# A change to a kernel

A Trainium2 kernel in Tile. Each change is traced through the code before it is run; then its result is given, and at the end why.

## The inputs

From the reference program:

~~~python
D_MODEL = 1024
BATCH = 1
SEQ = 1024
DEPTH = 2
DEC_BATCH = 8
DEC_SEQ = 4
PAST_LEN = 8192
PAGE_SIZE = 128
D_INNER = 2 * D_MODEL
LRU_BLOCK = 128
LRU_HEADS = D_INNER // LRU_BLOCK
LRU_CONV_W = 4
LRU_C = 8.0
CCM_CONV_W = 31
N_LRU = (DEPTH + 1) // 2
N_CCM = DEPTH // 2
RMS_EPS = 1e-6
LN_EPS = 1e-5
kernel_name = 'hawk_conformer_hybrid_step'
_first_inputs = setup_inputs
_narrow_inputs = setup_inputs
~~~

The reference program's inputs, by name, type and shape:

~~~text
x_prompt: float32 [1, 1024, 1024]
x_sample: float32 [8, 4, 1024]
state_lru_conv: float32 [1, 8, 3, 2048]
state_lru_h: float32 [1, 8, 2048]
state_ccm_conv: float32 [1, 8, 30, 2048]
norm_g: float32 [2, 1024]
final_norm_g: float32 [1024]
lru_w_in: float32 [1, 1024, 4096]
lru_conv_w: float32 [1, 4, 2048]
lru_conv_b: float32 [1, 2048]
lru_w_a: float32 [1, 16, 128, 128]
lru_b_a: float32 [1, 2048]
lru_w_i: float32 [1, 16, 128, 128]
lru_b_i: float32 [1, 2048]
lru_lam: float32 [1, 2048]
lru_w_out: float32 [1, 2048, 1024]
ccm_w_in: float32 [1, 1024, 6144]
ccm_b_in: float32 [1, 6144]
ccm_dw_w: float32 [1, 31, 2048]
ccm_dw_b: float32 [1, 2048]
ccm_ln_g: float32 [1, 2048]
ccm_ln_b: float32 [1, 2048]
ccm_w_out: float32 [1, 2048, 1024]
ccm_b_out: float32 [1, 1024]
~~~

## The kernel

This version passes the check below. Parts that the changes do not touch are left out, as marked.

~~~python
import numpy as np
import concourse.bacc as bacc
import concourse.bass as bass
import concourse.tile as tile
from concourse import mybir
from concourse.bass_utils import run_bass_kernel_spmd
F = mybir.dt.float32
FR = mybir.dt.float32r
AF = mybir.ActivationFunctionType
OP = mybir.AluOpType
AX = mybir.AxisListType
D = 1024
DI = 2048
NP = 1024
NB, NS = 8, 4
NT = NP + NB * NS
C = 352
NCH = NT // C
KD, KI = D // 128, DI // 128
W0, W1 = 4, 31
SLOT = 1088
NSLOT = 42
NQUICK = 2
NSMALL = 9
NPRE = 30
PRE0 = 8
MM = 9
PER = 29.0
NSH = 4
NSPILL = 12
GRP = (3, 2, 1, 0)
SQD = ()
TLS = True
M0 = (0,5,8,9,9)
SHL = 10.0
PRED = 2
GLU = 3.0
SUB = (0, 128, 224)
RMS_EPS, LN_EPS = 1e-6, 1e-5
_W = [("norm_g", 2 * KD), ("final_g", KD), ("conv_w", KI * W0), ("conv_b", KI), ("b_a", KI), ("b_i", KI),
      ("lam", KI), ("b_in", 3 * KI), ("dw_b", KI), ("ln_g", KI), ("ln_b", KI), ("b_out", KD)]
_S = [("h0", KI * NB), ("hist0", KI * NB * (W0 - 1))]
_L = [("dw_w", KI * W1)]
def _offsets(parts):
    off, n = {}, 0
    for name, w in parts:
        off[name] = n
        n += w
    return off, n
OFF, PAR = _offsets(_W)
OFF_S, PAR_S = _offsets(_S)
def build(tc, xT, par_d, ps_d, pl_d, win0, wg, wout0, win1, wout1, hist1, hist1n,
# ... lines 53 to 57 left out
    with ctx:
        cp = ctx.enter_context(tc.tile_pool(name="consts", bufs=1))
        gp = ctx.enter_context(tc.tile_pool(name="small", bufs=NSMALL))
        qp = ctx.enter_context(tc.tile_pool(name="quick", bufs=NQUICK))
        sl = ctx.enter_context(tc.tile_pool(name="slots", bufs=NSLOT))
        pp = ctx.enter_context(tc.tile_pool(name="psum", bufs=4, space=bass.MemoryType.PSUM))
        px = {}
        def psum_pool(name, bufs):
            if "ctx" in px:
                px.pop("ctx").close()
            px["ctx"] = ExitStack()
            px["pool"] = px["ctx"].enter_context(tc.tile_pool(
                name=name, bufs=bufs, space=bass.MemoryType.PSUM, reuse_waits="tile"))
        psum_pool("aux", 4)
        dr = ctx.enter_context(tc.tile_pool(name="scratch", bufs=1, space=bass.MemoryType.DRAM))
        def slot(dt=F, name="s", n=SLOT):
            return sl.tile([128, SLOT], dt, tag="s", name=name)[:, :n]
        def quick(name, n=SLOT):
            return qp.tile([128, SLOT], F, tag="q", name=name)[:, :n]
        def small(dt=F, name="g", n=C):
            return gp.tile([128, C], dt, tag="g", name=name)[:, :n]
        def bank(name="mm"):
            return pp.tile([128, 512], F, tag="mm", name=name)
        def aux(name):
            return px["pool"].tile([128, 512], F, tag="aux", name=name)
        def bank2(name):
            return px["pool"].tile([128, 1024], F, tag="cv", name=name)
        def cs(c):
            return slice(c * C, c * C + C)
        ev = []
        def at(t, fn, *a):
            ev.append((t, len(ev), fn, a))
        def flush():
            for _, _, fn, a in sorted(ev, key=lambda e: e[:2]):
                fn(*a)
            ev.clear()
        par = cp.tile([128, PAR], F, name="par")
        ident = cp.tile([128, 128], F, name="ident")
        ones = cp.tile([128, 1], F, name="ones")
        avg = cp.tile([128, 128], F, name="avg")
        c8 = cp.tile([128, 2, KI], F, name="c8")
        st_conv = cp.tile([128, KI, (NB + 1) * (W0 - 1)], F, name="st_conv")
        st_h = cp.tile([128, KI, NB + 1], F, name="st_h")
        sm = cp.tile([128, 64], F, name="sm")
        x1d = dr.tile([KD, 128, NT], F, name="x1d")
        zd = dr.tile([KI, 128, NT], F, name="zd")
        od = dr.tile([KI, 128, NT], F, name="od")
        ones_r = cp.tile([1, 128], FR, name="ones_r")
        nss = cp.tile([128, NB * NS], F, name="nss")
        wld = dr.tile([NPRE, 128, D], F, name="wld")
        lay = {}
        def P(name, i, n=1):
            if name in OFF_S:
                return lay[0][:, OFF_S[name] + i:OFF_S[name] + i + n]
            if name == "dw_w":
                return lay[1][:, i:i + n]
            return par[:, OFF[name] + i:OFF[name] + i + n]
        seq = []
        B = {}
# ... lines 117 to 119 left out
        def w_load(n):
            while state["load"] <= n and state["load"] < len(seq):
                i = state["load"]
                raws[i] = slot(name=f"wraw{i}_", n=1024)
                sp.dma_start(raws[i], seq[i])
                if i in early:
                    lows[i] = slot(name=f"wlow{i}_", n=1024)
                    sp.dma_start(lows[i], wld[early[i]])
                state["load"] += 1
        def w_conv(n, split=False):
            while state["conv"] <= n and state["conv"] < len(seq):
                i = state["conv"]
# ... lines 132 to 142 left out
        def w_use(n, ahead=1):
            w_conv(n + ahead)
            w_load(n + ahead + 1)
            return hls[n]
        def mm(ps, terms):
            n = len(terms)
            for i, (wh, wl, ah, al) in enumerate(terms):
                pe.matmul(ps, wh, ah, start=(i == 0), stop=False)
                pe.matmul(ps, wh, al, start=False, stop=False)
                pe.matmul(ps, wl, ah, start=False, stop=(i == n - 1))
        def in_terms(w, hn, c):
            h, l = w
            return [(h[:, k * 128:k * 128 + 128], l[:, k * 128:k * 128 + 128],
                     hn[k][0][:, cs(c)], hn[k][1][:, cs(c)]) for k in range(KD)]
        def rstd(accs, dim, eps, i):
            st = aux("st")
            for s, o in enumerate(SUB):
                for q, a in enumerate(accs):
                    pe.matmul(st[:, s:s + 1], a[:, o:o + 128], ones, start=(q == 0), stop=(q == len(accs) - 1))
            v, y, u = (sm[:, 12 * i + 3 * q:12 * i + 3 * q + 3] for q in range(3))
            dve.tensor_scalar(v, st[:, 0:3], 1.0 / dim, eps, op0=OP.mult, op1=OP.add)
            return newton(v, y, u)
        def newton(v, y, u):
            act.activation(u, v, AF.Sqrt)
            dve.reciprocal(y, u)
            dve.tensor_mul(u, y, y)
            dve.tensor_mul(u, u, v)
            dve.tensor_scalar(u, u, -0.5, 1.5, op0=OP.mult, op1=OP.add)
            dve.tensor_mul(y, y, u)
            return y
        def bcast(y, out):
            for s, o in enumerate(SUB):
                pe.transpose(out[:, o:o + 128], y[:, s:s + 1].to_broadcast([128, 128]), ident)
        def sumsq(a, xs, first, add):
            if first:
                act.activation(a, xs, AF.Square)
            else:
                q = small(name="sq")
                act.activation(q, xs, AF.Square)
                add.tensor_add(a, a, q)
        x1 = []
        hn0, hn1 = [], []
        seq += [win0[0], win0[KI], win0[1], win0[KI + 1]]
        for s in range(2, KI - 1):
            seq += [win0[s], win0[KI + s]]
            if s == 3:
                seq += [wout0[0, 0], wout0[0, 1]]
            elif 4 <= s < KI - 2:
                seq.append(wout0[s // 2 - 1, s % 2])
        seq += [win0[KI - 1], wout0[6, 0], win0[2 * KI - 1], wout0[6, 1], wout0[7, 0], wout0[7, 1]]
        n0 = len(seq)
        order = []
        order += [(q, j) for j in range(5) for q in "gv"]
        zn = 0
        for j in range(5, KI):
            order += [("g", j), ("v", j)]
            if (j - 5) % 4 != 3:
                order.append(("z", zn))
                zn += 1
        order += [("z", j) for j in range(zn, KI)]
        order = [(q, (j + 4 * GRP[0]) % KI if q == "z" else j) for q, j in order]
        seq += [win1[{"g": KI, "v": 0, "z": 2 * KI}[q] + j] for q, j in order]
        for g in range(4):
            seq += [wout1[GRP[g], o] for o in range(4)]
        early.update((n0 + PRE0 + q, q) for q in range(NPRE))
        def pre_load(i):
            r = B["pre", i] = quick("pre", 1024)
            sp.dma_start(r, seq[i])
        def pre_low(i):
            r = B.pop(("pre", i))
            h = slot(FR, "preh", 1024)
            act.activation(h, r, AF.Copy)
            (dve if early[i] % PRED == PRED - 1 else pool).tensor_sub(r, r, h.bitcast(F))
            sp.dma_start(wld[early[i]], r)
        x1.extend(slot(name=f"x1_{k}", n=NT) for k in range(KD))
        pool.dma_start(par, par_d)
        for c in range(NCH):
            for k in range(KD):
                sp.dma_start(x1[k][:, cs(c)], xT[k][:, cs(c)])
            if c < 2:
                w_load(2 * c + 1)
            if c == 0:
                lay[0] = cp.tile([128, KI * W1 + KI], F, tag="lay", name="lay0")
        pool.dma_start(lay[0][:, :PAR_S], ps_d)
        pool.memset(ones, 1.0)
        pool.memset(avg, 1.0 / DI)
        act.activation(ones_r, avg[0:1, :], AF.Copy, scale=float(DI))
        pool.memset(ident, 0.0)
        pool.affine_select(ident, ident, pattern=[[-1, 128]], compare_op=OP.not_equal, fill=1.0,
                           base=0, channel_multiplier=1)
        hn0.extend((slot(FR, "hh", NT), slot(FR, "hl", NT)) for _ in range(KD))
        def rms_sum(c, i, add, k=None):
            if i < 2:
                B["acc", c, i] = small(name="acc")
            sumsq(B["acc", c, i % 2], x1[i if k is None else k][:, cs(c)], i < 2, add)
        def rms_stat(c):
            y = rstd([B.pop(("acc", c, 0)), B.pop(("acc", c, 1))], D, RMS_EPS, c)
            B["pb", c] = aux("pb")
            bcast(y, B["pb", c])
        def hn_mul(c, k, g0):
            t_ = B["hn", c, k] = small(name="hn")
            dve.scalar_tensor_tensor(t_, x1[k][:, cs(c)], P("norm_g", g0 + k), B["pb", c][:, :C],
                                     op0=OP.mult, op1=OP.mult)
        def hn_high(hn, c, k):
            act.activation(hn[k][0][:, cs(c)], B["hn", c, k], AF.Copy)
        def hn_low(hn, c, k, eng):
            eng.tensor_sub(hn[k][1][:, cs(c)], B.pop(("hn", c, k)), hn[k][0][:, cs(c)].bitcast(F))
        def ev_hn(t_, hn, c, g0, step):
            for k in range(KD):
                at(t_ + step * k, hn_mul, c, k, g0)
                at(t_ + step * k + 0.5, hn_high, hn, c, k)
                at(t_ + step * k + 2 * step + 0.1, hn_low, hn, c, k, dve if k % 2 else pool)
        for c, b in enumerate((3.0, 13.0, 23.0)):
            for k in range(KD):
                at(b + 0.45 * k, rms_sum, c, k, dve)
            at(b + 5.0, rms_stat, c)
            if c == 0:
                at(b + 5.1, w_conv, 0, True)
                at(b + 9.0, w_conv, 1, True)
            ev_hn(b + 7.2, hn0, c, 0, 0.6)
        def softplus():
            lam = P("lam", 0, KI)
            lt = small(name="lt")
            L_ = [lt[:, q * KI:q * KI + KI] for q in range(8)]
            act.activation(L_[0], lam, AF.Abs)
            act.activation(L_[1], L_[0], AF.Sigmoid, scale=-1.0)
            dve.tensor_scalar(L_[2], L_[1], -1.0, 2.0, op0=OP.mult, op1=OP.add)
            dve.reciprocal(L_[3], L_[2])
            dve.tensor_mul(L_[4], L_[1], L_[3])
            dve.tensor_mul(L_[5], L_[4], L_[4])
            dve.tensor_scalar(L_[6], L_[5], 2.0 / 17, 2.0 / 15, op0=OP.mult, op1=OP.add)
            for q in range(6, -1, -1):
                dve.tensor_mul(L_[6], L_[6], L_[5])
                dve.tensor_scalar(L_[6], L_[6], 2.0 / (2 * q + 1), None, op0=OP.add)
            dve.tensor_mul(L_[6], L_[6], L_[4])
            dve.tensor_scalar(L_[7], lam, -1.0, 0.0, op0=OP.mult, op1=OP.max)
            dve.tensor_add(L_[6], L_[6], L_[7])
            dve.tensor_scalar(c8[:, 0], L_[6], 8.0, None, op0=OP.mult)
            dve.tensor_scalar(c8[:, 1], L_[6], -8.0, None, op0=OP.mult)
        def sv(ap, n):
            return ap.rearrange("p (b t) -> p b t", t=n)
        def xb_unit(s, wi, c):
            w_ = w_use(wi)
            if c == 0:
                B["pad", s] = slot(name=f"pad{s}", n=NP + 3 + NB * 7)
                pad = B["pad", s]
                pool.memset(pad[:, 0:3], 0.0)
                pool.tensor_copy(sv(pad[:, NP + 3:], 7)[:, :, 0:3], sv(P("hist0", s * NB * 3, NB * 3), 3))
            ps = bank(f"xp{s}_{c}_")
            mm(ps[:, :C], in_terms(w_, hn0, c))
            B["ps", "x", s, c] = ps
        def xb_evac(s, c):
            pad, ps = B["pad", s], B.pop(("ps", "x", s, c))
            if c < NCH - 1:
                act.activation(pad[:, 3 + c * C:3 + c * C + C], ps[:, :C], AF.Copy)
            else:
                n = NP - c * C
                act.activation(pad[:, 3 + c * C:3 + NP], ps[:, :n], AF.Copy)
                act.activation(sv(pad[:, NP + 3:], 7)[:, :, 3:7], sv(ps[:, n:C], NS), AF.Copy)
        def conv0(s, k):
# ... lines 303 to 320 left out
            del B["pad", s], B["acc", s]
        def split(key, src, lo):
            h, l = slot(FR, f"{key[0]}h{key[1]}", NT), slot(FR, f"{key[0]}l{key[1]}", NT)
            act.activation(h, src, AF.Copy)
            lo.tensor_sub(l, src, h.bitcast(F))
            B[key] = (h, l)
        def xc_split(s):
            split(("xcs", s), B["xc", s], dve)
        def gate_w(s):
            r = small(name="graw", n=256)
            sp.dma_start(r, wg[s])
            h = small(FR, "gwh", 256)
            l = small(FR, "gwl", 256)
            act.activation(h, r, AF.Copy)
            pool.tensor_sub(l, r, h.bitcast(F))
            B["gw", s] = (h, l)
        def z_unit(s, wi, c):
            ps = bank(f"zp{s}_{c}_")
            mm(ps[:, :C], in_terms(w_use(wi), hn0, c))
            B["ps", "z", s, c] = ps
        def z_evac(s, c):
            ps = B.pop(("ps", "z", s, c))
            if c == 0:
                B["zs", s] = slot(name=f"zs{s}", n=NT)
            act.activation(B["zs", s][:, cs(c)], ps[:, :C], AF.Silu)
        def gate_unit(s, u):
            g, c = divmod(u, NCH)
            h, l = B["gw", s]
            xh, xl = B["xcs", s]
            ps = aux(f"gp{s}_{u}_")[:, :C]
            mm(ps, [(h[:, g * 128:g * 128 + 128], l[:, g * 128:g * 128 + 128], xh[:, cs(c)], xl[:, cs(c)])])
            if c == 0:
                B["ri"[g], s] = slot(name=f"{'ri'[g]}{s}", n=NT)
            act.activation(B["ri"[g], s][:, cs(c)], ps, AF.Sigmoid, bias=P("b_a" if g == 0 else "b_i", s))
            if u == 2 * NCH - 1:
                del B["gw", s], B["xcs", s]
        def chain(s, q):
            r, i = B["r", s], B["i", s]
            smp = slice(NP, NT, NS)
# ... lines 360 to 396 left out
            else:
                if s < KI - 1:
                    split(("gs", s), B["zs", s], pool)
                del B["zs", s], B["r", s], B["i", s]
        def out_unit(ws, k, c):
            ps = bank(f"op{ws[0][0]}_{k}_{c}_")
            terms = []
            for p, wi in ws:
                h, l = hls[wi]
                for kk in range(2):
                    o = kk * 512 + k % 4 * 128
                    gh, gl = B["gs", 2 * p + kk]
                    terms.append((h[:, o:o + 128], l[:, o:o + 128], gh[:, cs(c)], gl[:, cs(c)]))
            mm(ps[:, :C], terms)
            B["ps", "o", k, c] = ps
        def out_evac(k, c):
            ps = B.pop(("ps", "o", k, c))
            dve.tensor_add(x1[k][:, cs(c)], ps[:, :C], x1[k][:, cs(c)])
        UNIT = 3.585
        t = 16.5
        wi = 0
        def ev_in(f, g, s, c):
            nonlocal t
            at(t, f, s, wi, c)
            t += UNIT
            at(t, g, s, c)
        def ev_conv(s):
            for k in range(W0):
                at(t + 0.3 + 1.25 * k, conv0, s, k)
            at(t + 5.4, xc_split, s)
            at(t + 6, gate_w, s)
        def ev_xb(s):
            nonlocal wi
            for c in range(NCH):
                ev_in(xb_unit, xb_evac, s, c)
            wi += 1
            ev_conv(s)
        def ev_z(s):
            nonlocal wi
            for c in range(NCH):
                ev_in(z_unit, z_evac, s, c)
            wi += 1
        def ev_out(p, hf):
            nonlocal t, wi
            at(t, w_use, wi)
            for ob in range(4):
                for c in range(NCH):
                    at(t, out_unit, [(p, wi)], hf * 4 + ob, c)
                    t += UNIT / 4
                    at(t, out_evac, hf * 4 + ob, c)
            wi += 1
        def ev_gate(s):
            nonlocal t
            for u in range(2 * NCH):
                at(t, gate_unit, s, u)
                t += 0.45
            ds_ = (0.5, 1.6, 4.8, 6.6, 7.2, 8.4, 9.8) if s < KI - 1 else (0.5, 1.6, 4.8, 6.6, 7.2, 10.9, 11.0)
            for q, d in enumerate(ds_):
                at(t + d, chain, s, q)
        for c in range(NCH):
            if c < NCH - 1:
                for n, (f, g) in enumerate(((xb_unit, xb_evac), (z_unit, z_evac)) * 2):
                    wi = n
                    ev_in(f, g, n // 2, c)
            else:
                for n, f, g in ((0, xb_unit, xb_evac), (2, xb_unit, xb_evac), (1, z_unit, z_evac),
                                (3, z_unit, z_evac)):
                    wi = n
                    ev_in(f, g, n // 2, c)
                    if n % 2 == 0:
                        ev_conv(n // 2)
        at(t, softplus)
        wi = 4
        ev_xb(2)
        ev_gate(0)
        ev_z(2)
        ev_gate(1)
        ev_xb(3)
        ev_gate(2)
        ev_z(3)
        ev_out(0, 0)
        ev_out(0, 1)
        ev_gate(3)
        for s in range(4, KI - 1):
            ev_xb(s)
            ev_z(s)
            if s < KI - 2:
                ev_out(s // 2 - 1, s % 2)
            ev_gate(s)
        for q in range(NPRE):
            tq = 130.0 + (t - 130.0) * q / NPRE
            at(tq, pre_load, n0 + PRE0 + q)
            at(tq + 6.0, pre_low, n0 + PRE0 + q)
        ev_xb(KI - 1)
        ev_out(6, 0)
        ev_gate(KI - 1)
        ev_z(KI - 1)
        for q in range(3):
            at(t - 9 + 3 * q, w_conv, wi + q)
        t += 2.0
        def new_hn1():
            hn1.extend((slot(FR, "hh", NT), slot(FR, "hl", NT)) for _ in range(KD))
        def spill_x1(k):
            sp.dma_start(x1d[k], x1[k])
        for c in range(NCH):
            for i in range(KD):
                k = (i + 4) % KD
                at(t, out_unit, [(6, wi), (7, wi + 2)] if k >= 4 else [(7, wi + 1)], k, c)
                t += UNIT / 2 if k >= 4 else UNIT / 4
                at(t, out_evac, k, c)
                at(t + 0.4, rms_sum, c, i, dve if i % 2 else pool, k)
            at(t + 1.5, rms_stat, c)
            if c == 0:
                at(t + 3, new_hn1)
            ev_hn(t + 4, hn1, c, KD, 0.75)
        for k in range(KD):
            at(t + 12, spill_x1, k)
        wi += 3
        assert wi == n0
        def l1_unit(q, j, wi, c):
            ps = bank(f"{q}p{j}_{c}_")
            mm(ps[:, :C], in_terms(w_use(wi), hn1, c))
            B["ps", q, j, c] = ps
        def l1_evac(q, j, c):
            ps = B.pop(("ps", q, j, c))
            if c == 0 and (q, j) not in B:
                B[q, j] = slot(name=f"{q}{j}", n=NT)
            o = B[q, j][:, cs(c)]
# ... lines 525 to 532 left out
        def glu(j):
            v, g = B.pop(("v", j)), B.pop(("g", j))
            cpad = B["c", j] = slot(name=f"cpad{j}", n=NP + W1 - 1)
            spad = B["s", j] = small(name=f"spad{j}", n=272)
            s3 = sv(spad, W1 - 1 + NS)
            sp.dma_start(s3[:, :, 0:W1 - 1], sv(hist1[j], W1 - 1))
            dve.memset(cpad[:, 0:W1 - 1], 0.0)
            dve.tensor_mul(s3[:, :, W1 - 1:], sv(v[:, NP:], NS), sv(g[:, NP:], NS))
            dve.tensor_mul(cpad[:, W1 - 1:], v[:, :NP], g[:, :NP])
            act.dma_start(o_cp[j], cpad[:, NP:])
            act.dma_start(o_cs[j].rearrange("p (b t) -> p b t", t=NS), s3[:, :, W1 - 1:])
        M = list(M0) + [MM] * (KI - len(M0))
        def dw(j, k, n=1):
            return P("dw_w", j * W1 + k, n)
        def prod(j, k):
            p = slot(name=f"part{j}_", n=NP) if k == 0 else quick(f"prod{j}_{k}", NP)
            act.activation(p, B["c", j][:, k:k + NP], AF.Identity, scale=dw(j, k),
                           bias=P("dw_b", j) if k == 0 else 0.0)
            if k == 0:
                B["part", j] = p
            else:
                pool.tensor_add(B["part", j], B["part", j], p)
        def tap(j, k):
            x = B["c", j][:, k:k + NP]
            if k == M[j]:
                B["cps", j] = bank2(f"cv{j}_")
                if j < 2:
                    for h in (0, 512):
                        pe.matmul(B["cps", j][:, h:h + 512], ones_r, hn1[0][0][0:1, h:h + 512], start=True, stop=True)
                if k == 0:
                    dve.tensor_scalar(B["cps", j], x, dw(j, k), P("dw_b", j), op0=OP.mult, op1=OP.add)
                    return
                y = B.pop(("part", j))
            else:
                y = B["cps", j]
            if k == W1 - 1:
                B["o", j] = slot(name=f"co{j}", n=NT)
                o = B["o", j][:, :NP]
            else:
                o = B["cps", j]
            dve.scalar_tensor_tensor(o, x, dw(j, k), y, op0=OP.mult, op1=OP.add)
            if k == W1 - 1:
                del B["cps", j], B["c", j]
        def smp_mul(j):
            t_ = B["st", j] = slot(name=f"smp{j}", n=NB * NS * W1)
            s_, w = B.pop(("s", j)), dw(j, 0, W1)
            win = bass.AP(tensor=s_.tensor, offset=s_.offset, ap=[s_.ap[0], [W1 - 1 + NS, NB], [1, NS], [1, W1]])
            wb = bass.AP(tensor=w.tensor, offset=w.offset, ap=[w.ap[0], [0, NB], [0, NS], [1, W1]])
            pool.tensor_mul(t_.rearrange("p (b t w) -> p b t w", b=NB, t=NS), win, wb)
        def smp_red(j):
            o = B["o", j][:, NP:]
            dve.tensor_reduce(o, B.pop(("st", j)).rearrange("p (n w) -> p n w", w=W1), axis=AX.X, op=OP.add)
            if j < NSH:
                dve.tensor_scalar(o, o, P("dw_b", j), None, op0=OP.add)
            else:
                dve.scalar_tensor_tensor(o, o, P("dw_b", j), nss, op0=OP.add, op1=OP.add)
        def csum(j):
            if j == 1:
                B["sum"] = slot(name="sum", n=NT)
                pool.tensor_add(B["sum"], B["o", 0], B["o", 1])
            elif j:
                pool.tensor_add(B["sum"], B["sum"], B["o", j])
        def shift_make():
            r = B["nsr"] = slot(FR, "nsr", NT)
            for c in range(NCH):
                ps = bank(f"sh{c}_")
                pe.matmul(ps[0:1, :C], avg[:, 0:1], B["sum"][:, cs(c)], start=True, stop=True)
                act.activation(r[0:1, cs(c)], ps[0:1, :C], AF.Copy, scale=-float(KI // NSH))
        def shift_wide():
            n = B["nsb"] = slot(name="nsb", n=NT)
            for c in range(NCH):
                ps = bank(f"sw{c}_")
                pe.matmul(ps[:, :C], ones_r, B["nsr"][0:1, cs(c)], start=True, stop=True)
                act.activation(n[:, cs(c)], ps[:, :C], AF.Copy)
            pool.tensor_copy(nss, n[:, NP:])
            dve.scalar_tensor_tensor(B["sum"], n, float(NSH), B["sum"], op0=OP.mult, op1=OP.add)
        def shift_sub(j):
            dve.tensor_add(B["o", j], B["o", j], B["nsb"])
            if j == NSH - 1:
                del B["nsb"]
        def shift_mm(j):
            for h in (0, 512):
                pe.matmul(B["cps", j][:, h:h + 512], ones_r, B["nsr"][0:1, h:h + 512], start=False, stop=True,
                          skip_group_check=True)
            if j == KI - 1:
                del B["nsr"]
        def square(j):
            if j == 0:
                q = B["ssq"] = slot(name="ssq", n=NT)
            else:
                q = quick("sq", NT)
            act.activation(q, B["o", j], AF.Square)
            if j == KI - 1:
                B["sq"] = q
            elif j:
                (dve if j in SQD else pool).tensor_add(B["ssq"], B["ssq"], q)
            if j < NSPILL:
                sp.dma_start(od[j], B.pop(("o", j)))
        t1 = t
        ready = {}
        def l1_begin():
            lay[1] = cp.tile([128, KI * W1 + KI], F, tag="lay", name="lay1")
            sp.dma_start(lay[1][:, :KI * W1], pl_d)
            sp.dma_start(o_lconv, st_conv.rearrange("p a b -> p (a b)"))
            sp.dma_start(o_lh, st_h.rearrange("p a b -> p (a b)"))
        at(t1 + 4, l1_begin)
        at(t1 + 20, psum_pool, "conv", 2)
        at(t1 + 200, lambda: sp.dma_start(o_ch, hist1n))
        for c in range(NCH):
            for n, (q, j) in enumerate(order[:2]):
                at(t, l1_unit, q, j, wi + n, c)
                t += UNIT
                at(t, l1_evac, q, j, c)
        ready[0] = t
        wi += 2
        for q, j in order[2:]:
            for c in range(NCH):
                at(t, l1_unit, q, j, wi, c)
                t += UNIT
                at(t, l1_evac, q, j, c)
            wi += 1
            if q == "v":
                ready[j] = t
        t_in = t
        S = t1 + 24.0
        t_s = S + PER * (NSH + 1) + 3.5 + SHL
        at(t_s, shift_make)
        at(t_s + 3.5, shift_wide)
        for j in range(KI):
            gl = ready[j] + (GLU if j > 3 else 0.6)
            st = max(S + PER * j, gl + 1.4)
            lead = min(PER, st - gl - 1.4)
            at(gl, glu, j)
            for k in range(M[j]):
                at(st - lead + (lead - 2.0) * k / M[j], prod, j, k)
            at(st + 1.0, smp_mul, j)
            n = W1 - M[j]
            for k in range(M[j], W1):
                f = 2.0 * (k - M[j]) / n
                at(st + PER * (f if j < KI - 1 or f < 1 else 1 + (f - 1) * 0.55), tap, j, k)
            end = st + PER * (2 if j < KI - 1 else 1.55)
            at(end - 0.01, smp_red, j)
            if j < KI - 1:
                at(end + 0.5, csum, j)
            if j < NSH:
                at(t_s + 7 + 3 * j, shift_sub, j)
                at(t_s + 8.5 + 3 * j, square, j)
            else:
                at(max(t_s + 6, st + 0.25 * PER), shift_mm, j)
                at(end + 1, square, j)
        E = end
        wb = n0 + 3 * KI
        x2, nhl = [], {}
        def ln_mu(c):
            if c == 0:
                B["mub"], B["rb"] = slot(name="mub", n=NT), slot(name="rb", n=NT)
            m = aux("mu")
            pe.matmul(m[:, :C], avg, B["sum"][:, cs(c)], start=True, stop=False)
            pe.matmul(m[:, :C], avg, B["o", KI - 1][:, cs(c)], start=False, stop=True)
            act.activation(B["mub"][:, cs(c)], m[:, :C], AF.Copy)
        def ln_stat(c):
            st = aux("st")
            for q, accs in enumerate(((B["ssq"], B["sq"]), (B["sum"], B["o", KI - 1]))):
                for s, o in enumerate(SUB):
                    for i, a in enumerate(accs):
                        pe.matmul(st[:, 3 * q + s:3 * q + s + 1], a[:, c * C + o:c * C + o + 128], ones,
                                  start=(i == 0), stop=(i == 1))
            v, y, u = (sm[:, 12 * c + 3 * q:12 * c + 3 * q + 3] for q in range(3))
            dve.tensor_scalar(u, st[:, 3:6], 1.0 / DI, None, op0=OP.mult)
            dve.tensor_scalar(v, st[:, 0:3], 1.0 / DI, LN_EPS, op0=OP.mult, op1=OP.add)
            dve.tensor_mul(u, u, u)
            dve.tensor_sub(v, v, u)
            B["y", c] = newton(v, y, u)
        def ln_bcast(c):
            m = aux("pb")
            bcast(B.pop(("y", c)), m)
            act.activation(B["rb"][:, cs(c)], m[:, :C], AF.Copy)
        def n_cols(j, c):
            return slice(0, NT) if c is None else cs(c)
        def n_place(j, c):
            if c is None:
                return slot(FR, f"nh{j}", NT), slot(FR, f"nl{j}", NT)
            if j % 4 == 0:
                for q in range(3):
                    nhl[c, q] = slot(FR, f"n{c}_", NT)
            return tuple(nhl[c, q // 3][:, cs(q % 3)] for q in (2 * (j % 4), 2 * (j % 4) + 1))
        def n_at(j, c):
            if ("at", j, None) in nhl:
                return tuple(q[:, cs(c)] for q in nhl["at", j, None])
            return nhl["at", j, c]
        def n_load(j, c):
            if c is None:
                B["z", j, c] = quick("zr", NT)
                sp.dma_start(B["z", j, c], zd[j])
            else:
                q = j % 4
                if q == 0:
                    B["zr"] = quick("zr", NT)
                z = B["z", j, c] = B["zr"][:, cs(q)] if q < 3 else small(name="zr")
                sp.dma_start(z, zd[j][:, cs(c)])
            if j < NSPILL and ("o", j) not in B:
                B["o", j] = slot(name=f"co{j}", n=NT)
                sp.dma_start(B["o", j], od[j])
        def n_ctr(j, c):
            d, w = B["o", j][:, n_cols(j, c)], n_cols(j, c)
            dve.tensor_sub(d, d, B["mub"][:, w])
            dve.tensor_mul(d, d, B["rb"][:, w])
        def n_silu(j, c):
            d = B["o", j][:, n_cols(j, c)]
            act.activation(d, d, AF.Silu, scale=P("ln_g", j), bias=P("ln_b", j))
        def n_gate(j, c):
            d = B["o", j][:, n_cols(j, c)]
            dve.tensor_mul(d, d, B.pop(("z", j, c)))
        def n_high(j, c):
            nhl["at", j, c] = n_place(j, c)
            act.activation(nhl["at", j, c][0], B["o", j][:, n_cols(j, c)], AF.Copy)
        def n_low(j, c, eng):
            h, l = nhl["at", j, c]
            eng.tensor_sub(l, B["o", j][:, n_cols(j, c)], h.bitcast(F))
            if c is None or c == NCH - 1:
                del B["o", j]
        def ev_n(t_, j, c, step=1.3):
            at(t_, n_ctr, j, c)
            at(t_ + 0.3 * step, n_silu, j, c)
            at(t_ + 1.1 * step, n_gate, j, c)
            at(t_ + 1.5 * step, n_high, j, c)
            at(t_ + 2.3 * step, n_low, j, c, dve if j % 2 else pool)
        def x2_load(ob, c):
            if c == 0:
                x2.append(slot(name=f"x2_{ob}", n=NT))
            sp.dma_start(x2[ob][:, cs(c)], x1d[ob][:, cs(c)])
        def y_unit(i, ob, c, w):
            h, l = hls[w]
            ps = B["ps", "y", ob, c] = bank(f"yp{i}_{ob}_{c}_")
            terms = []
            for kk in range(4):
                f = kk * 256 + ob % 2 * 128
                terms.append((h[:, f:f + 128], l[:, f:f + 128]) + n_at(4 * GRP[i] + kk, c))
            mm(ps[:, :C], terms)
        def y_evac(i, ob, c):
            ps, x = B.pop(("ps", "y", ob, c)), x2[ob][:, cs(c)]
            if i == 0:
                dve.scalar_tensor_tensor(x, ps[:, :C], P("b_out", ob), x, op0=OP.add, op1=OP.add)
            else:
                dve.tensor_add(x, ps[:, :C], x)
        def y_sum(c, ob, add):
            if ob < 2:
                B["acc", c, ob] = small(name="acc")
            sumsq(B["acc", c, ob % 2], x2[ob][:, cs(c)], ob < 2, add)
        def y_out(c, ob):
            x = x2[ob][:, cs(c)]
            dve.scalar_tensor_tensor(x, x, P("final_g", ob), B["pb", c][:, :C], op0=OP.mult, op1=OP.mult)
            (sp if ob % 2 else act).dma_start(yT[ob][:, cs(c)], x)
        at(E, psum_pool, "fin", 4)
        YU = UNIT / 2
        t = max(t_in, E + 15.5)
        at(E + 0.5, ln_mu, 0)
        at(E + 1.5, ln_stat, 0)
        at(E + 2, ln_mu, 1)
        at(E + 2.2, ln_mu, 2)
        at(E + 5, ln_bcast, 0)
        at(E + 5.1, ln_stat, 1)
        at(E + 5.2, ln_stat, 2)
        at(E + 9, ln_bcast, 1)
        at(E + 9, ln_bcast, 2)
        for c in range(NCH):
            b = max(E + 6.0, t - 9.5)
            for kk in range(4):
                j = 4 * GRP[0] + kk
                at(b - 8, n_load, j, c)
                ev_n(b + 1.8 * kk, j, c)
            for ob in range(KD):
                at(t - 4 + 0.2 * ob, x2_load, ob, c)
            for ob in range(KD):
                if c == 0 and ob % 2 == 0:
                    at(t - 3.0, w_conv, wb + ob // 2)
                at(t, y_unit, 0, ob, c, wb + ob // 2)
                t += YU
                at(t, y_evac, 0, ob, c)
        for i in range(1, 4):
            for kk in range(4):
                j = 4 * GRP[i] + kk
                q = t - (43.0 if i > 1 else 28.0) + (9.0 if i > 1 else 5.5) * kk
                at(q - 6, n_load, j, None)
                ev_n(q, j, None, 3.0)
            if i < 3:
                for ob in range(KD):
# ... lines 820 to 834 left out
            def stat(c):
                y = rstd([B.pop(("acc", c, 0)), B.pop(("acc", c, 1))], D, RMS_EPS, c)
                B["pb", c] = aux("pb")
                bcast(y, B["pb", c])
# ... lines 839 to 843 left out
def _cm(v):
    v = np.asarray(v)
    n = v.shape[-1] // 128
    v = v.reshape(v.shape[:-1] + (n, 128))
    r = v.ndim
    return v.transpose((r - 1, r - 2) + tuple(range(r - 2))).reshape(128, -1)
def _slabs(w):
    n = w.shape[1] // 128
    return np.ascontiguousarray(w.reshape(KD, 128, n, 128).transpose(2, 1, 0, 3)).reshape(n, 128, D)
def kernel(**a):
# ... lines 854 to 884 left out
    args = {k: nc.dram_tensor(k, v.shape, F, kind="ExternalInput").ap() for k, v in ins.items()}
    args.update({k: nc.dram_tensor(k, s, F, kind="ExternalOutput").ap() for k, s in outs.items()})
# ... lines 887 to 902 left out
~~~

## The check

Each version is built for the chip and then run in the instruction-level simulator with its race detector on. The run must end, and the outputs must be finite and agree with the reference within bounds. A version can fail by a data race, a semaphore race, a deadlock, NaN or inf, wrong values, a read of memory that it has not written, or a refusal by the build. The simulator fills memory that was never written with NaN and refuses most reads of bytes that still belong to an earlier tile. Tile gives a tile its slot at its first write; tiles of one tag take their slots in the order in which the code first writes them, while other ready work may be reordered; a deadlock over slots is found when the kernel is built.

## Change 1, to the kernel above

~~~diff
--- before.py
+++ after.py
@@ -25,7 +25,7 @@
 NPRE = 30
 PRE0 = 8
 MM = 9
-PER = 29.0
+PER = 30.0
 NSH = 4
 NSPILL = 12
 GRP = (3, 2, 1, 0)
@@ -35,6 +35,28 @@
 SHL = 10.0
 PRED = 2
 GLU = 3.0
+DBG = 0
+W1E = ()
+NF = 2
+HNT = 4
+BCT = 3.4
+SU_T = 15.0
+SU_SUM = (3.0, 14.2, 27.0)
+SU_STAT = (8.2, 20.0, 33.0)
+SU_BC = (11.5, 23.0, 36.0)
+SU_HN = (12.2, 24.0, 37.0)
+SU_W = (9.0, 11.3, 16.0, 18.5)
+SU_ST = 0.7
+HST = 1.0
+LATE = {0: 5, 15: 8}
+LNL = 13.0
+EARLY = 1.3
+STEADY = 1.0
+FIRST = "X2 G0 Z2 G1 X3 Z3 G2 O0 O1 G3".split()
+FINAL = "X14 X15 G14 Z14 O12 G15 Z15".split()
+PREA = 0
+PREB = -25
+WCE = 9
 SUB = (0, 128, 224)
 RMS_EPS, LN_EPS = 1e-6, 1e-5
 _W = [("norm_g", 2 * KD), ("final_g", KD), ("conv_w", KI * W0), ("conv_b", KI), ("b_a", KI), ("b_i", KI),
@@ -183,13 +205,14 @@
         x1 = []
         hn0, hn1 = [], []
         seq += [win0[0], win0[KI], win0[1], win0[KI + 1]]
-        for s in range(2, KI - 1):
-            seq += [win0[s], win0[KI + s]]
-            if s == 3:
-                seq += [wout0[0, 0], wout0[0, 1]]
-            elif 4 <= s < KI - 2:
-                seq.append(wout0[s // 2 - 1, s % 2])
-        seq += [win0[KI - 1], wout0[6, 0], win0[2 * KI - 1], wout0[6, 1], wout0[7, 0], wout0[7, 1]]
+        steps = [(c, int(n)) for c, n in ((q[0], q[1:]) for q in FIRST)]
+        for s in range(4, KI - 2):
+            steps += [("X", s), ("Z", s), ("O", s - 2), ("G", s)]
+        steps += [(c, int(n)) for c, n in ((q[0], q[1:]) for q in FINAL)]
+        for c, n in steps:
+            if c != "G":
+                seq.append({"X": lambda: win0[n], "Z": lambda: win0[KI + n], "O": lambda: wout0[n // 2, n % 2]}[c]())
+        seq += [wout0[6, 1], wout0[7, 1], wout0[7, 0]]
         n0 = len(seq)
         order = []
         order += [(q, j) for j in range(5) for q in "gv"]
@@ -231,14 +254,15 @@
         pool.affine_select(ident, ident, pattern=[[-1, 128]], compare_op=OP.not_equal, fill=1.0,
                            base=0, channel_multiplier=1)
         hn0.extend((slot(FR, "hh", NT), slot(FR, "hl", NT)) for _ in range(KD))
-        def rms_sum(c, i, add, k=None):
-            if i < 2:
+        def rms_sum(c, i, add, k=None, accs=2):
+            if i < accs:
                 B["acc", c, i] = small(name="acc")
-            sumsq(B["acc", c, i % 2], x1[i if k is None else k][:, cs(c)], i < 2, add)
+            sumsq(B["acc", c, i % accs], x1[i if k is None else k][:, cs(c)], i < accs, add)
         def rms_stat(c):
-            y = rstd([B.pop(("acc", c, 0)), B.pop(("acc", c, 1))], D, RMS_EPS, c)
+            B["y", c] = rstd([B.pop(("acc", c, i)) for i in range(2) if ("acc", c, i) in B], D, RMS_EPS, c)
+        def rms_bcast(c):
             B["pb", c] = aux("pb")
-            bcast(y, B["pb", c])
+            bcast(B.pop(("y", c)), B["pb", c])
         def hn_mul(c, k, g0):
             t_ = B["hn", c, k] = small(name="hn")
             dve.scalar_tensor_tensor(t_, x1[k][:, cs(c)], P("norm_g", g0 + k), B["pb", c][:, :C],
@@ -252,14 +276,14 @@
                 at(t_ + step * k, hn_mul, c, k, g0)
                 at(t_ + step * k + 0.5, hn_high, hn, c, k)
                 at(t_ + step * k + 2 * step + 0.1, hn_low, hn, c, k, dve if k % 2 else pool)
-        for c, b in enumerate((3.0, 13.0, 23.0)):
+        for c in range(NCH):
             for k in range(KD):
-                at(b + 0.45 * k, rms_sum, c, k, dve)
-            at(b + 5.0, rms_stat, c)
-            if c == 0:
-                at(b + 5.1, w_conv, 0, True)
-                at(b + 9.0, w_conv, 1, True)
-            ev_hn(b + 7.2, hn0, c, 0, 0.6)
+                at(SU_SUM[c] + 0.5 * k, rms_sum, c, k, dve, None, 1)
+            at(SU_STAT[c], rms_stat, c)
+            at(SU_BC[c], rms_bcast, c)
+            ev_hn(SU_HN[c], hn0, c, 0, SU_ST)
+        for n, b in enumerate(SU_W):
+            at(b, w_conv, n)
         def softplus():
             lam = P("lam", 0, KI)
             lt = small(name="lt")
@@ -413,8 +437,9 @@
             ps = B.pop(("ps", "o", k, c))
             dve.tensor_add(x1[k][:, cs(c)], ps[:, :C], x1[k][:, cs(c)])
         UNIT = 3.585
-        t = 16.5
+        t = SU_T
         wi = 0
+        z_end, z_wait = {0, 1}, []
         def ev_in(f, g, s, c):
             nonlocal t
             at(t, f, s, wi, c)
@@ -436,6 +461,10 @@
             for c in range(NCH):
                 ev_in(z_unit, z_evac, s, c)
             wi += 1
+            z_end.add(s)
+            for i, (tq, b, q) in enumerate(z_wait):
+                at(max(tq, t + 0.5 + 0.5 * i), chain, b, q)
+            z_wait.clear()
         def ev_out(p, hf):
             nonlocal t, wi
             at(t, w_use, wi)
@@ -451,8 +480,12 @@
                 at(t, gate_unit, s, u)
                 t += 0.45
             ds_ = (0.5, 1.6, 4.8, 6.6, 7.2, 8.4, 9.8) if s < KI - 1 else (0.5, 1.6, 4.8, 6.6, 7.2, 10.9, 11.0)
+            f = EARLY if s < 4 else STEADY if s < KI - 1 else 1.0
             for q, d in enumerate(ds_):
-                at(t + d, chain, s, q)
+                if q < 5 or s in z_end:
+                    at(t + d * f, chain, s, q)
+                else:
+                    z_wait.append((t + d * f, s, q))
         for c in range(NCH):
             if c < NCH - 1:
                 for n, (f, g) in enumerate(((xb_unit, xb_evac), (z_unit, z_evac)) * 2):
@@ -467,33 +500,19 @@
                         ev_conv(n // 2)
         at(t, softplus)
         wi = 4
-        ev_xb(2)
-        ev_gate(0)
-        ev_z(2)
-        ev_gate(1)
-        ev_xb(3)
-        ev_gate(2)
-        ev_z(3)
-        ev_out(0, 0)
-        ev_out(0, 1)
-        ev_gate(3)
-        for s in range(4, KI - 1):
-            ev_xb(s)
-            ev_z(s)
-            if s < KI - 2:
-                ev_out(s // 2 - 1, s % 2)
-            ev_gate(s)
+        for i, (c, n) in enumerate(steps):
+            if i == len(FIRST):
+                t_pre = t
+            {"X": ev_xb, "Z": ev_z, "G": ev_gate, "O": lambda n: ev_out(n // 2, n % 2)}[c](n)
         for q in range(NPRE):
-            tq = 130.0 + (t - 130.0) * q / NPRE
+            tq = t_pre + PREA + (t + PREB - t_pre - PREA) * q / NPRE
             at(tq, pre_load, n0 + PRE0 + q)
             at(tq + 6.0, pre_low, n0 + PRE0 + q)
-        ev_xb(KI - 1)
-        ev_out(6, 0)
-        ev_gate(KI - 1)
-        ev_z(KI - 1)
         for q in range(3):
-            at(t - 9 + 3 * q, w_conv, wi + q)
+            at(t - WCE + 3 * q, w_conv, wi + q)
         t += 2.0
+        for q, d in enumerate(W1E):
+            at(t + d, w_conv, n0 + q)
         def new_hn1():
             hn1.extend((slot(FR, "hh", NT), slot(FR, "hl", NT)) for _ in range(KD))
         def spill_x1(k):
@@ -501,14 +520,15 @@
         for c in range(NCH):
             for i in range(KD):
                 k = (i + 4) % KD
-                at(t, out_unit, [(6, wi), (7, wi + 2)] if k >= 4 else [(7, wi + 1)], k, c)
+                at(t, out_unit, [(6, wi), (7, wi + 1)] if k >= 4 else [(7, wi + 2)], k, c)
                 t += UNIT / 2 if k >= 4 else UNIT / 4
                 at(t, out_evac, k, c)
                 at(t + 0.4, rms_sum, c, i, dve if i % 2 else pool, k)
             at(t + 1.5, rms_stat, c)
+            at(t + BCT, rms_bcast, c)
             if c == 0:
                 at(t + 3, new_hn1)
-            ev_hn(t + 4, hn1, c, KD, 0.75)
+            ev_hn(t + HNT, hn1, c, KD, HST)
         for k in range(KD):
             at(t + 12, spill_x1, k)
         wi += 3
@@ -552,6 +572,20 @@
                 B["part", j] = p
             else:
                 pool.tensor_add(B["part", j], B["part", j], p)
+        def late(j, k):
+            first = k == W1 - LATE[j]
+            p = slot(name=f"late{j}_", n=NP) if first else quick(f"prod{j}_{k}", NP)
+            act.activation(p, B["c", j][:, k:k + NP], AF.Identity, scale=dw(j, k))
+            if first:
+                B["late", j] = p
+            else:
+                pool.tensor_add(B["late", j], B["late", j], p)
+        def merge(j):
+            ps, p = B.pop(("cps", j)), B.pop(("late", j))
+            B["o", j] = slot(name=f"co{j}", n=NT)
+            for w in (slice(0, C), slice(C, NP)) if j == KI - 1 else (slice(0, NP),):
+                dve.tensor_add(B["o", j][:, w], ps[:, w], p[:, w])
+            del B["c", j]
         def tap(j, k):
             x = B["c", j][:, k:k + NP]
             if k == M[j]:
@@ -610,6 +644,13 @@
             dve.tensor_add(B["o", j], B["o", j], B["nsb"])
             if j == NSH - 1:
                 del B["nsb"]
+        def last(w):
+            if w.start == 0:
+                B["sq"] = quick("sq", NT)
+            o, q, eng = B["o", KI - 1][:, w], B["sq"][:, w], dve if w.start == 0 else pool
+            act.activation(q, o, AF.Square)
+            eng.tensor_add(B["sum"][:, w], B["sum"][:, w], o)
+            eng.tensor_add(B["ssq"][:, w], B["ssq"][:, w], q)
         def shift_mm(j):
             for h in (0, 512):
                 pe.matmul(B["cps", j][:, h:h + 512], ones_r, B["nsr"][0:1, h:h + 512], start=False, stop=True,
@@ -622,9 +663,7 @@
             else:
                 q = quick("sq", NT)
             act.activation(q, B["o", j], AF.Square)
-            if j == KI - 1:
-                B["sq"] = q
-            elif j:
+            if j:
                 (dve if j in SQD else pool).tensor_add(B["ssq"], B["ssq"], q)
             if j < NSPILL:
                 sp.dma_start(od[j], B.pop(("o", j)))
@@ -639,13 +678,13 @@
         at(t1 + 20, psum_pool, "conv", 2)
         at(t1 + 200, lambda: sp.dma_start(o_ch, hist1n))
         for c in range(NCH):
-            for n, (q, j) in enumerate(order[:2]):
+            for n, (q, j) in enumerate(order[:NF]):
                 at(t, l1_unit, q, j, wi + n, c)
                 t += UNIT
                 at(t, l1_evac, q, j, c)
         ready[0] = t
-        wi += 2
-        for q, j in order[2:]:
+        wi += NF
+        for q, j in order[NF:]:
             for c in range(NCH):
                 at(t, l1_unit, q, j, wi, c)
                 t += UNIT
@@ -666,11 +705,18 @@
             for k in range(M[j]):
                 at(st - lead + (lead - 2.0) * k / M[j], prod, j, k)
             at(st + 1.0, smp_mul, j)
-            n = W1 - M[j]
-            for k in range(M[j], W1):
-                f = 2.0 * (k - M[j]) / n
-                at(st + PER * (f if j < KI - 1 or f < 1 else 1 + (f - 1) * 0.55), tap, j, k)
-            end = st + PER * (2 if j < KI - 1 else 1.55)
+            nl = LATE.get(j, 0)
+            n = W1 - M[j] - nl
+            end = st + 2 * PER * (n + (nl > 0)) / (W1 - MM)
+            if j == KI - 1 and end > st + PER:
+                end = st + PER + 0.55 * (end - st - PER)
+            for k in range(M[j], W1 - nl):
+                x = st + 2 * PER * (k - M[j]) / (W1 - MM)
+                at(x if j < KI - 1 or x < st + PER else st + PER + 0.55 * (x - st - PER), tap, j, k)
+            for k in range(nl):
+                at(st + 1.5 + (end - st - 3.0) * k / nl, late, j, W1 - nl + k)
+            if nl:
+                at(end - 0.3, merge, j)
             at(end - 0.01, smp_red, j)
             if j < KI - 1:
                 at(end + 0.5, csum, j)
@@ -679,34 +725,40 @@
                 at(t_s + 8.5 + 3 * j, square, j)
             else:
                 at(max(t_s + 6, st + 0.25 * PER), shift_mm, j)
-                at(end + 1, square, j)
+                if j < KI - 1:
+                    at(end + 1, square, j)
         E = end
+        if DBG: print("nominal t1 %.1f S %.1f E %.1f t_in %.1f" % (t1, S, E, t_in))
         wb = n0 + 3 * KI
         x2, nhl = [], {}
         def ln_mu(c):
-            if c == 0:
-                B["mub"], B["rb"] = slot(name="mub", n=NT), slot(name="rb", n=NT)
-            m = aux("mu")
-            pe.matmul(m[:, :C], avg, B["sum"][:, cs(c)], start=True, stop=False)
-            pe.matmul(m[:, :C], avg, B["o", KI - 1][:, cs(c)], start=False, stop=True)
-            act.activation(B["mub"][:, cs(c)], m[:, :C], AF.Copy)
-        def ln_stat(c):
-            st = aux("st")
-            for q, accs in enumerate(((B["ssq"], B["sq"]), (B["sum"], B["o", KI - 1]))):
+            m = B["mu", c] = aux("mu")
+            pe.matmul(m[:, :C], avg, B["sum"][:, cs(c)], start=True, stop=True)
+        def ln_sums(c):
+            st = B["st", c] = bank("st")
+            for q, a in enumerate((B["ssq"], B["sum"])):
                 for s, o in enumerate(SUB):
-                    for i, a in enumerate(accs):
-                        pe.matmul(st[:, 3 * q + s:3 * q + s + 1], a[:, c * C + o:c * C + o + 128], ones,
-                                  start=(i == 0), stop=(i == 1))
-            v, y, u = (sm[:, 12 * c + 3 * q:12 * c + 3 * q + 3] for q in range(3))
-            dve.tensor_scalar(u, st[:, 3:6], 1.0 / DI, None, op0=OP.mult)
-            dve.tensor_scalar(v, st[:, 0:3], 1.0 / DI, LN_EPS, op0=OP.mult, op1=OP.add)
+                    pe.matmul(st[:, 3 * q + s:3 * q + s + 1], a[:, c * C + o:c * C + o + 128], ones,
+                              start=True, stop=True)
+        def ln_stat(cl):
+            w = 3 * len(cl)
+            v, y, u = (sm[:, (9 if cl[0] else 0) + w * q:(9 if cl[0] else 0) + w * q + w] for q in range(3))
+            for i, c in enumerate(cl):
+                st = B.pop(("st", c))
+                dve.tensor_scalar(u[:, 3 * i:3 * i + 3], st[:, 3:6], 1.0 / DI, None, op0=OP.mult)
+                dve.tensor_scalar(v[:, 3 * i:3 * i + 3], st[:, 0:3], 1.0 / DI, LN_EPS, op0=OP.mult, op1=OP.add)
+                B["y", c] = y[:, 3 * i:3 * i + 3]
             dve.tensor_mul(u, u, u)
             dve.tensor_sub(v, v, u)
-            B["y", c] = newton(v, y, u)
+            newton(v, y, u)
         def ln_bcast(c):
-            m = aux("pb")
+            m = B["pb", c] = aux("pb")
             bcast(B.pop(("y", c)), m)
-            act.activation(B["rb"][:, cs(c)], m[:, :C], AF.Copy)
+        def ln_keep(c):
+            if "rb" not in B:
+                B["mub"], B["rb"] = slot(name="mub", n=NT), slot(name="rb", n=NT)
+            act.activation(B["mub"][:, cs(c)], B.pop(("mu", c))[:, :C], AF.Copy)
+            act.activation(B["rb"][:, cs(c)], B.pop(("pb", c))[:, :C], AF.Copy)
         def n_cols(j, c):
             return slice(0, NT) if c is None else cs(c)
         def n_place(j, c):
@@ -735,8 +787,10 @@
                 sp.dma_start(B["o", j], od[j])
         def n_ctr(j, c):
             d, w = B["o", j][:, n_cols(j, c)], n_cols(j, c)
-            dve.tensor_sub(d, d, B["mub"][:, w])
-            dve.tensor_mul(d, d, B["rb"][:, w])
+            dve.tensor_sub(d, d, B["mu", 0][:, :C] if c == 0 else B["mub"][:, w])
+        def n_scale(j, c):
+            d, w = B["o", j][:, n_cols(j, c)], n_cols(j, c)
+            dve.tensor_mul(d, d, B["pb", 0][:, :C] if c == 0 else B["rb"][:, w])
         def n_silu(j, c):
             d = B["o", j][:, n_cols(j, c)]
             act.activation(d, d, AF.Silu, scale=P("ln_g", j), bias=P("ln_b", j))
@@ -751,8 +805,9 @@
             eng.tensor_sub(l, B["o", j][:, n_cols(j, c)], h.bitcast(F))
             if c is None or c == NCH - 1:
                 del B["o", j]
-        def ev_n(t_, j, c, step=1.3):
-            at(t_, n_ctr, j, c)
+        def ev_n(t_, j, c, step=1.3, lead=0.0):
+            at(t_ - lead, n_ctr, j, c)
+            at(t_, n_scale, j, c)
             at(t_ + 0.3 * step, n_silu, j, c)
             at(t_ + 1.1 * step, n_gate, j, c)
             at(t_ + 1.5 * step, n_high, j, c)
@@ -785,22 +840,30 @@
             (sp if ob % 2 else act).dma_start(yT[ob][:, cs(c)], x)
         at(E, psum_pool, "fin", 4)
         YU = UNIT / 2
-        t = max(t_in, E + 15.5)
-        at(E + 0.5, ln_mu, 0)
-        at(E + 1.5, ln_stat, 0)
-        at(E + 2, ln_mu, 1)
-        at(E + 2.2, ln_mu, 2)
-        at(E + 5, ln_bcast, 0)
-        at(E + 5.1, ln_stat, 1)
-        at(E + 5.2, ln_stat, 2)
-        at(E + 9, ln_bcast, 1)
-        at(E + 9, ln_bcast, 2)
+        t = max(t_in, E + LNL)
+        at(E, last, slice(0, C))
+        at(E + 0.1, last, slice(C, NT))
+        at(E + 1.2, ln_mu, 0)
+        at(E + 1.3, ln_sums, 0)
+        at(E + 3.0, ln_stat, (0,))
+        at(E + 3.5, ln_mu, 1)
+        at(E + 3.6, ln_sums, 1)
+        at(E + 5.0, ln_bcast, 0)
+        at(E + 5.1, ln_sums, 2)
+        at(E + 9, ln_stat, (1, 2))
+        at(E + 11, ln_bcast, 1)
+        at(E + 12, ln_keep, 1)
+        at(E + 14.2, ln_mu, 2)
+        at(E + 14.3, ln_bcast, 2)
+        at(E + 15, ln_keep, 2)
         for c in range(NCH):
-            b = max(E + 6.0, t - 9.5)
+            b = max(E + 5.5, t - 8.5)
             for kk in range(4):
                 j = 4 * GRP[0] + kk
                 at(b - 8, n_load, j, c)
-                ev_n(b + 1.8 * kk, j, c)
+                ev_n(b + 1.0 * kk, j, c, lead=2.2 - 0.3 * kk)
+            if c == 0:
+                at(b + 8.5, ln_keep, 0)
             for ob in range(KD):
                 at(t - 4 + 0.2 * ob, x2_load, ob, c)
             for ob in range(KD):
~~~

### Trace

1. The diff, hunk by hunk.
- Constants: `PER` 30, `NF`, `LATE = {0: 5, 15: 8}`, `SU_*` times, `FIRST`, `FINAL`.
- `seq` is built from `steps`; the tail becomes `wout0[6,1], [7,1], [7,0]`.
- `rms_sum` gains `accs`; `rms_stat` splits off `rms_bcast` (`B["y"]`, `B["pb"]`, tag aux).
- Layer-0 start-up uses one accumulator and four early `w_conv`.
- `z_end`/`z_wait` defer `chain` steps 5 and 6.
- A step loop replaces the `ev_*` calls; pre-load times move.
- Tail `out_unit` swaps `wi + 1` and `wi + 2`.
- New `late`, `merge`, `last` (tags s, q, cv).
- `square` no longer handles j = 15.
- Tap, late and merge times.
- `ln_mu`, `ln_sums` (now tag mm), `ln_stat`, `ln_bcast`, `ln_keep`; `n_ctr` and `n_scale` read PSUM for c = 0.
- Final schedule around `E`.

2. Does `wi` match `seq`? There are 4 initial entries. FIRST has 6 non-G steps, the loop 10 × 3 = 30, FINAL 5 (X14 X15 Z14 O12 Z15), the tail 3: n0 = 48 = 32 + 16. Each non-G `ev_*` does `wi += 1`, so 4 + 41 + 3 = 48 and `assert wi == n0` holds. O0..O12 give `wout0[0,0]`..`[6,0]`; O(s−2) at s = 4 is `[1,0]`, needing gs2 and gs3, both gated in FIRST.

3. Tail weights. wi = `[6,1]`, wi+1 = `[7,1]`, wi+2 = `[7,0]`. For k ≥ 4 (half 1) the unit takes `(6, wi), (7, wi + 1)`; for k < 4 it takes `(7, wi + 2)`, half 0. The swap follows the new order.

4. Deferred chain. G2 now follows Z3, and Z2 precedes it. Only G14... also follows: order X14 X15 G14 Z14, so s = 14 is not in `z_end`, and steps 5, 6 are queued until Z14 ends, at T + 0.5 and T + 1.0. G15 precedes Z15 likewise: steps at max(gate + 10.9, gate + 10.755 + 0.5) = +11.255 and +11.755, ahead of the tail at +12.755. O12 needs gs12 and gs13; G13 ended five slabs earlier. O0 needs gs1, finished before X3 ends. O2 needs gs3: chain step 6 at G3 + 9.8 × 1.3 = 12.7, O2 at G3 + 21.5. The deciding lines of `chain`, `conv0` and `w_conv` are left out.

5. Are the `pb` and `y` keys set before use? Start-up: stat 8.2, bcast 11.5, `hn_mul` from 12.2; last `hn_high` at 12.2 + 4.9 + 0.5 = 17.6, last `hn_low` at 12.2 + 4.9 + 1.5 = 18.6. The first `xb_unit` is at `SU_T` = 15.0.

6. Does that first unit read `hn0` before it is written? `at(t, f, s, wi, c)` with t = 15.0 calls `xb_unit(0, 0, 0)`, which emits `mm(ps[:, :C], in_terms(w_, hn0, c))` over k = 0..7, reading `hn0[k][0][:, 0:352]` and `hn0[k][1]`. The writers for c = 0: `hn_high` at 12.7 + 0.7k and `hn_low` at 13.7 + 0.7k. At 15.0 only highs k = 0..3 (12.7, 13.4, 14.1, 14.8) and lows k = 0, 1 (13.7, 14.4) would have been emitted, if t stayed at 15.0.

7. The same count on the passing code must be resolved. There `ev_hn(10.2, ..., 0.6)` puts the last `hn_low` at 10.2 + 4.2 + 1.3 = 15.7 and `t = 16.5`, so all writes precede the first unit. For c = 1: units start at 16.5 + 4 × 3.585 = 30.84, last low at 20.2 + 5.5 = 25.7. For c = 2: 45.18 against 35.7. The passing code emits every writer first. Step 6 therefore marks a real difference.

8. Does anything move t or the event order? `t = SU_T` is followed only by `wi = 0`, `z_end`, function definitions, then the loop whose first call is `ev_in(xb_unit, xb_evac, 0, 0)`: `at(t, f, ...)` comes before `t += UNIT`. `flush` sorts by `e[:2]`, time then insertion. So `xb_unit` at 15.0 is traced before `hn_low` k = 2 (15.1), `hn_high` k = 4 (15.5) and the rest up to 18.6. The SU constants as printed give this; `ev_hn(SU_HN[c], hn0, c, 0, SU_ST)` has no offset.

9. The other chunks. c = 1: units start at 15 + 14.34 = 29.34; lows run 24 + 0.7k + 1.5, last at 30.4; highs last at 29.4. So high k = 7 (29.4) and lows k = 6, 7 (29.7, 30.4) come after the unit at 29.34. c = 2: units at 43.68; last low at 37 + 6.4 = 43.4, in time. Chunks 0 and 1 are read early, chunk 2 is not.

10. What the early read meets. The `hn0` tiles are created by `hn0.extend((slot(FR, "hh", NT), slot(FR, "hl", NT)) ...)` with no write; Tile gives the slot at the first write. In trace order the matmul term k = 2 reads `hn0[2][1]`, a tile with no writer yet; dependencies follow the traced access history, so the read has no producer, and the later `hn_low` becomes a write after that read. Ten tiles (highs 4..7, lows 2..7) are in this state. The read is of bytes never written under that name: NaN fill or foreign bytes. Whether the builder refuses a read of a tile with no slot is not stated; the Trainium skill does not say.

11. Is the printed reading complete? `flush()` is called in left-out lines 839 to 843 or elsewhere unseen; no printed `flush` lies between the start-up events and `t = SU_T`. Lines 303 to 320 and 360 to 396 are inside `conv0` and `chain`, so a flush there at build level does not fit the indentation of the passing timeline, whose times 16.5 > 15.7 are chosen for one shared sort.

12. Layer-1 norm, same question. Per chunk the tail takes 4 × 1.79 + 4 × 0.90 = 10.755. For c = 2, `ev_hn(t + 4, ..., 1.0)` has the last low at t1 + 4 + 7 + 2.1 = 13.1; the c = 2 unit is at t1 + 4 × 3.585 = 14.34. For c = 1: last low at t1 + 2.3, unit at 7.17. For c = 0: t1 − 8.4, unit at t1. `new_hn1` at t + 3 precedes `hn_high` at t + 4.5, and `rms_bcast` at t + 3.4 precedes `hn_mul`. In order.

13. `late`/`merge`. j = 0: M = 0, taps 0..25, late 26..30; last tap at st + 68.2, merge at st + 73.3. j = 15: taps 9..22, late 23..30; `merge` creates `B["o"]` before `smp_red`. `merge` has one PSUM input. `last` at `E` follows `smp_red` at E − 0.01 and adds j = 15 once to `sum` and `ssq`.

14. Final norm. aux (4 bufs): mu0, mu1, pb0, pb1, then mu2 and pb2 after `ln_keep(1)` at 12 and `ln_keep(0)` at b + 8.5 = E + 14. `n_ctr` c = 0 at E + 3.3 follows `ln_mu` 1.2; `n_scale` 5.5 follows `ln_bcast` 5.0. `sm` ranges 0..9 and 9..27 are disjoint. For c = 1, b ≥ E + 18.8, after the keep.

15. Weighing. Weight order, late taps and the final norm close. The fault in steps 6 to 10 sits at the first matmul group of the kernel and is fixed by trace order, not by schedule: `xb_unit` at 15.0 reads `hn0` chunks written at 15.1 to 18.6. The forecast is a read of memory not yet written, with a build refusal or NaN as the lesser alternatives.

Verdict before the run: it reads memory that it has not written, or goes out of bounds (chance of passing: 7 in 100).

### Result

The version read memory that it had not written, or went out of bounds.

~~~text
RuntimeError: Attempt to read data for sbuf tensor hl_144 (id: 34) accessed memory that's uninitialized
~~~

## Trying a fix

Steps 6 to 10 found it: hl_144, the uninitialized SBUF tensor, carries the low-half name "hl" of hn0, read from 15.0. A repair must start after 18.6 for chunk 0 and 16.06 for chunk 1; raising SU_T covers both and keeps the startup spacing.

~~~diff
--- before.py
+++ after.py
@@ -41,5 +41,5 @@
 HNT = 4
 BCT = 3.4
-SU_T = 15.0
+SU_T = 19.0
 SU_SUM = (3.0, 14.2, 27.0)
 SU_STAT = (8.2, 20.0, 33.0)
~~~

Units now start at 19.0, 33.34 and 47.68, after the last low writes at 18.6, 30.4 and 43.4. Later events follow t and shift together. Weights 2 and 3 are converted before the first pad, and may press on the 42 slots. The hidden risk is larger: cps of j = 2 starts at S + 60 while j = 0 holds its bank pair until S + 73.3, so a slot deadlock is possible. Chance of passing: 73 in 100.

The patched version passed the check.

The pass confirms that `SU_T = 19.0` cures the early reads; the patched version was not run on a chip. It gives up the change's early start at 15.0. "A repair must start after 18.6" holds only while `SU_HN` and `SU_ST` stay: earlier writers would also serve. The slot deadlock feared in the forecast did not occur. The change's other hunks passed together; no run tested one alone.

## Why change 1 failed

`flush` sorts `ev` by time before it emits the events, and Tile orders a read only after writes traced before it. A read traced before its writer has no producer, and the writer then becomes a write after that read.

In the original kernel `t = 16.5` lay after the last `hn_low` of chunk 0 at 15.7, which protected these lines. The change moved that unit to 15.0 and that `hn_low` to 18.6.

A chip would compute wrong values too: the matmul reads whatever bytes lie in that SBUF, and the real write is ordered after it.

The trace in hindsight. Steps 6 and 8 decided it; step 10 named `hn0[2][1]`, which fits the "hl" name in the message.

Step 4 has three false statements, none affecting the outcome. "Only G14... also follows": G14 precedes Z14, and G15 precedes Z15, as the step itself goes on to show. "G13 ended five slabs earlier": three slabs lie between, X14, X15 and Z14. "gs1, finished before X3 ends": chain step 6 stands at G1 + 9.8 × 1.3 = 12.74, while X3 ends at G1 + 10.755; it falls inside Z3, still ahead of O0.

The result settles step 10: the build accepted the read and the simulator refused it. Step 11 rested on the left-out `flush()` call, and both the message and the pass of the patched version agree with it. Step 4 rested on left-out lines of `chain`. Step 15 is wrong to place the fault at the first matmul group of the kernel: `rms_stat` at 8.2 emits the `rstd` matmuls earlier, and the fault sits at the first `xb_unit`.

To carry over. When a change retimes events in a kernel that emits its instructions sorted by a nominal time, compute for each chunk the time of the last writer of a tile and compare it with the time of the first reader. A reader traced first does not wait for that writer; at equal times the order of the `at` calls decides.
